# A change to a kernel

A Trainium2 kernel in raw Bass. Each change is traced through the code before it is run; then its result is given, and at the end why.

## The inputs

From the reference program:

~~~python
D_MODEL = 1024
BATCH = 1
SEQ = 512
DEPTH = 1
CHUNK = 64
EPS = 1e-6
D_MIX = D_MODEL
CONV_K = 4
SSD_HEADS = 8
SSD_HEAD_DIM = 64
SSD_DIM = SSD_HEADS * SSD_HEAD_DIM
SSD_GROUPS = 2
SSD_STATE = 128
SSD_CONV_DIM = SSD_DIM + 2 * SSD_GROUPS * SSD_STATE
ATT_HEADS = 4
ATT_KV_HEADS = 2
ATT_HEAD_DIM = 64
ATT_DIM = ATT_HEADS * ATT_HEAD_DIM
ATT_KV_DIM = ATT_KV_HEADS * ATT_HEAD_DIM
WINDOW = 128
WIN_CHUNKS = WINDOW // CHUNK
GDN_HEADS = 4
GDN_HEAD_K = 64
GDN_HEAD_V = 64
GDN_KDIM = GDN_HEADS * GDN_HEAD_K
GDN_DIM = GDN_HEADS * GDN_HEAD_V
GDN_CONV_DIM = 2 * GDN_KDIM + GDN_DIM
FF = ((8 * D_MODEL // 3 + 255) // 256) * 256
IN_SIZES = (ATT_DIM, ATT_KV_DIM, ATT_KV_DIM,
            SSD_DIM, SSD_CONV_DIM, SSD_HEADS,
            GDN_CONV_DIM, GDN_DIM, GDN_HEADS, GDN_HEADS)
IN_COLS = sum(IN_SIZES)
DEPTH_2 = 2
HEAD_DIM = 64
H_A = 8
KV_RANK = 128
H_IDX = 8
D_IDX = 64
TOPK_MAX = 256
H_B = 8
Q_BLOCK = 128
N_BUCKETS = 32
T5_MAX_DIST = 128
G_C = 8
CHUNK_2 = 128
def setup_inputs(seed=0):
    out = dict(first_inputs(seed))
    for name, value in second_inputs(seed + 1).items():
        if name != "x":
            out[name + "_2"] = value
    return out
def setup_inputs(seed=0):
    import zlib
    import numpy as np
    out = dict(_drawn_inputs(seed))
    spreads = {}
    factors = {'attn_sinks': 7.189, 'ssd_conv_b': 3.073, 'od_sgu_g_2': 8.0, 'od_sgu_b_2': 3.572}
    for name, (base, spread) in spreads.items():
        noise = np.random.default_rng([zlib.crc32(name.encode()), seed]).standard_normal(out[name].shape)
        drawn = base * np.exp(spread * noise) if base else spread * noise
        out[name] = __import__('jax').numpy.asarray(drawn.astype(out[name].dtype))
    for name, factor in factors.items():
        out[name] = (out[name] * factor).astype(out[name].dtype)
    return out
~~~

## The kernel

This version passes the check below. Parts that the changes do not touch are left out, as marked.

~~~python
import math
from contextlib import ExitStack
import numpy as np
import concourse.bass as bass
from concourse import mybir
ALU = mybir.AluOpType
ACT = mybir.ActivationFunctionType
F32 = mybir.dt.float32
F32R = mybir.dt.float32r
AXX = mybir.AxisListType.X
NEG = -1.0e30
TAKEN = -3.0e38
# ... lines 13 to 93 left out
C_CONV = ((67, 89), (115, 137))
DOWN = (39, 89, 137)
AFTER_DOWN = (51, 52, 101, 102)
# ... lines 97 to 103 stand in the diff
class Line:
    def __init__(self, sem, by=1):
        self.sem, self.by, self.place, self.n, self.known = sem, by, {}, 0, False
    def one(self, *name):
        self.n += 1
        if name:
            assert self.known or name not in self.place, name
            assert not self.known or self.place[name] == self.n, name
            self.place[name] = self.n
        return self.sem, self.by
    def at(self, *name):
        if not name:
            return self.last()
        return self, self.by * self.place[name] if self.known else 0
# ... lines 118 to 131 left out
    def wait_ge(self, line, value):
        if value > self.seen.get(id(line), 0):
            self.e.wait_ge(line.sem, value)
            self.seen[id(line)] = value
# ... lines 136 to 157 left out
    at, ready = {n: 0 for n in chains}, {n: 0.0 for n in chains}
# ... lines 159 to 182 left out
def run(steps):
    for _ in steps:
        pass
# ... lines 186 to 197 left out
def build(nc, ins, out):
# ... lines 199 to 207 left out
    with ctx:
        names = [0]
        base = (nc.sbuf_base + 63) // 64 * 64
        def at(name, offset, shape, dt=F32):
            names[0] += 1
            return nc.alloc_sbuf_tensor_at(f"{name}_{names[0]}", shape, dt, offset=base + offset)
# ... lines 214 to 232 left out
        raw = [R0("raw", [128, 2048]) for _ in range(2)]
        wH = [R0("wH", [128, 2048], F32R) for _ in range(2)]
        wL = [R0("wL", [128, 2048], F32R) for _ in range(2)]
        XRES = up(R0.at)
# ... lines 237 to 243 left out
        rows = [R0("rows", [128, 1024]) for _ in range(2)]
        st = R0("st", [128, 64])
        BIG = up(R0.at)
        ps = [ctx.enter_context(nc.psum_tensor(f"ps{i}", [128, 512], F32)) for i in range(8)]
# ... lines 248 to 279 left out
        S = R("S", [128, 4, 256])
# ... lines 281 to 301 left out
        qkv, kb, qe, knT, kbT, qnT, Dg, XT, X, P1, uu2, wT, XTf, og, ogz, Sg, vn = ([] for _ in range(17))
# ... lines 303 to 337 left out
        R.at = up(R.at)
# ... lines 339 to 342 left out
        JUNK = up(R.at)
# ... lines 344 to 347 left out
        scaled_f = at("scaled_f", XRES + 16384, [128, 8, 512])
        parts_f = at("parts_f", XRES + 32768, [128, 8, 512])
        junk_f = at("junk_f", JUNK, [128, 4, 128])[:, :, :]
# ... lines 351 to 413 left out
        def q4v(t):
            return t.rearrange("p (n c) -> p n c", n=4)
# ... lines 416 to 428 left out
        def spread(name, lo=0, hi=1):
            return ins[name][lo:hi, :].partition_broadcast(128).rearrange("p a n -> p (a n)")
        def halves_of(c):
            n = chunk_width(plan[c])
            k = plan[c][3]
            cut = n // k * ((k + 1) // 2)
            return slice(0, cut), slice(cut, n)
# ... lines 436 to 445 left out
        landed = [Line(sem(f"weights_landed{r}"), 16) for r in range(2)]
        landed_extra = [Line(sem(f"weights_landed_extra{r}"), 16) for r in range(2)]
        prod = Line(sem("product_done"))
        cast = Line(sem("high_half_done"))
        low_dve, low_pool = Line(sem("low_half_done_dve")), Line(sem("low_half_done_pool"))
        turned_pe, turned_hi, turned_lo = Line(sem("turned")), Line(sem("turned_high")), Line(sem("turned_low"))
        D = {n: Line(sem("dma_" + n), 16) for n in (
            "x0", "x1", "x2", "x3", "cols", "pm", "ident", "U", "brow", "lev", "abias", "ssd_nw", "gain", "oneh", "rb", "u_out", "u_rows", "staged", "stored",
            "row", "x_again", "ones_q", "ones_k", "CM", "wuk", "wuv", "far", "near", "cum_q", "cum_k", "sgg", "sgw", "sgb", "out")}
        pre, ev, gate, att, ssd, gdn0, gdn1, sums, mix, res, ffn, even, idx, unit, lat, odd, sgu, ln, dn = stages = [
            Marks(sem, n) for n in ("pre", "evac", "gate", "att", "ssd", "gdn0", "gdn1", "sums", "mix", "res", "ffn", "even", "index",
                                    "unit", "latent", "odd", "sgu", "norm", "down")]
        gdn = (gdn0, gdn1)
        lines = [*landed, *landed_extra, prod, cast, low_dve, low_pool, turned_pe, turned_hi, turned_lo, *D.values()]
        for m in stages:
            lines += m.lines()
        def low(c):
# ... lines 463 to 472 stand in the diff
        raw_landed = (landed[1], landed[0], *landed_extra)
# ... lines 474 to 482 left out
        def w_source(v):
            o = 1024 * (v % 2)
# ... lines 485 to 491 stand in the diff
        def part(i, h):
            return parts_f[:, 4 * h:4 * h + 4, 128 * i:128 * i + 128]
        def whole(t, i):
            return t[:, :, 128 * i:128 * i + 128]
        def q8v(t):
            return t.rearrange("p (n c) -> p n c", n=8)
        def w_half(t, v):
            return t[v % 4 // 2][:, 1024 * (v % 2):1024 * (v % 2) + 1024]
# ... lines 500 to 503 left out
        def half_free(n, v):
            if v < 4:
                return dn.pe.at(n, "done", 9) if v < 2 else dn.pe.at(n, "P5", 1)
            return dn.pe.at(n, "P4", 1) if v in (8, 9) else dn.pe.at(n, "done", 7 + v)
        def pe_program(e):
            w = Waits(e)
            bank = [[] for _ in range(8)]
            def clear(*ids):
                for b in ids:
# ... lines 513 to 518 stand in the diff
                return e.matmul(o, lo, m_hi, start=False, stop=end)
            def feat(c, banks, tag, emptied):
                H, L = weights(c)
                for t in range(tiles_of(c)):
                    b, s = banks[t], slice(128 * t, 128 * t + 128)
# ... lines 524 to 535 left out
            def feat_lead(c, tag, emptied, between):
                for pair in range(2):
                    cs = slice(256 * pair, 256 * pair + 256)
# ... lines 539 to 593 left out
                    m.then_inc(*turned_pe.one(tag, i, j))
                    bank[b] = [turned_lo.at(tag, i, j)]
# ... lines 596 to 602 stand in the diff
                    for p in ("P1", "P6", "P7", "P5"):
                        a, b, ready = first[p]
                        ns = slice(512 * b, 512 * b + 512)
                        w.wait_ge(*dn.dve.at(n, "alo", q))
                        w.wait_ge(*dn.dve.at(n, ready, q))
                        for j in range(2):
                            if q == 0:
                                clear(banks[p][j])
                            ms = slice(256 * a + 128 * j, 256 * a + 128 * j + 128)
                            m = three(ps[banks[p][j]][:, :], agH[r][:, ms], agL[r][:, ms], wH[r][:, ns], wL[r][:, ns], q == 0, q == 10)
# ... lines 613 to 615 left out
                        m.then_inc(*dn.pe.one(n, "done", q))
                for j in range(2):
# ... lines 618 to 624 stand in the diff
                def part_b(v, p, kk, j, start, end):
# ... lines 626 to 631 stand in the diff
                    for kk in range(2):
                        for j in range(2):
                            if v == 0 and kk == 0:
                                clear(banks["P4"][j])
                            m = part_b(v, "P4", kk, j, v == 0 and kk == 0, False)
                    m.then_inc(*dn.pe.one(n, "done", 11 + v))
                for j in range(2):
                    for v, kk in ((4, 0), (4, 1), (5, 0)):
                        ready_b(v)
                        m = part_b(v, "P4", kk, j, False, v == 5)
                    m.then_inc(*dn.pe.one(n, "P4", j))
                    bank[banks["P4"][j]] = [dn.dve.at(n, "P4", j)]
                for v in range(6, 13):
                    ready_b(v)
                    for p in ("P2", "P3"):
# ... lines 647 to 669 stand in the diff
            turn_first(0)
            turn_first(1)
# ... lines 672 to 950 left out
            def scaled(tag, h):
# ... lines 952 to 1080 left out
            def ln_stage(n, a, b, sH, sL, ready, turns=True, early={}):
                def emptied(h):
                    return lambda i: [ln.dve.at(n, "add", i, h)]
                def turn_ln(i):
                    turn_x(("ln", n), i, [ln.dve.at(n, "x", i)])
                def first_two():
                    turn_ln(0)
                    turn_ln(1)
                run(tok(a, False, sH, sL, ready, [0, 1, 2, 3], emptied(0), {}, early))
                run(tok(b, True, sH, sL, ready, [4, 5, 6, 7], emptied(1),
                        {(3, 0): first_two, (3, 1): lambda: turn_ln(2)} if turns else {}))
                return lambda: turn_ln(3)
            def conv_ffn(n, turn3):
                c0, tag = C_CONV[n][0], ("ln", 2 * n)
# ... lines 1095 to 1139 left out
        def ffn_start():
            return [turned_pe.at("xn", 3, 1), res.dve.at("xn", 3), D["u_out"].at()]
        def even_start():
            return [dn.pe.at(0, "P3", 1), res.dve.at("f", "x", 1)]
        def conv_start(n):
            return [sgu.dve.at("lo", 7)] if n else [turned_pe.at("mix", 3, 0)]
        PAIR = (7, 5)
# ... lines 1147 to 1153 stand in the diff
            return {"first": [], "xn": [prod.at(16, i)], "res": [], ("ln", 0): [prod.at(66, i)],
                    ("ln", 1): [], ("ln", 2): [prod.at(114, i)]}[tag]
        def tok_side(chunks, tail, split, on_end, between={}, early={}):
            for parts, order, first, end in tok_groups(plan, chunks, tail):
# ... lines 1158 to 1171 left out
        def feat_side(c, split, on_tile, middle=None, when=4):
            split(c)
            split(c + 1)
            for t in range(tiles_of(c)):
                for k in range(7):
                    if k == when and middle:
                        middle()
                    yield
                on_tile(t)
                yield
# ... lines 1182 to 1196 left out
        def act_program(e):
            w = Waits(e)
            split_done = set()
# ... lines 1200 to 1207 left out
            def high_outer(n, k):
                src, hi, _ = outer(k)
# ... lines 1210 to 1215 left out
            def down(n, turn_tile, finish):
                for q in range(1, 11):
                    high_a(n, q)
                    if q > 1:
                        high_outer(n, q - 2)
                high_b(n, 0)
                high_b(n, 1)
                for j in range(2):
                    w.wait_ge(*dn.pe.at(n, "P1", j))
                    e.activation(part(j, 0), q4v(ps[4 + j][:, :]), ACT.Copy).then_inc(*dn.act.one(n, "P1", j))
                high_outer(n, 9)
                high_b(n, 2)
                high_b(n, 3)
                high_outer(n, 10)
                for v in range(4, 9):
                    high_b(n, v)
                finish(2)
                high_b(n, 9)
                high_b(n, 10)
                finish(3)
                high_b(n, 11)
                high_b(n, 12)
                high_b(n, 13)
                turn_tile(2)
                high_b(n, 14)
# ... lines 1241 to 1249 stand in the diff
                    return
                split_done.add(c)
                if plan[c][3] in (0, 11):
# ... lines 1253 to 1264 stand in the diff
                    w.wait_ge(*turned_pe.at(tag, i, j))
                    for p in turn_free(tag, i):
                        w.wait_ge(*p)
                    e.activation(hH[:, 4 * j:4 * j + 4, 128 * i:128 * i + 128], ht(b), ACT.Copy).then_inc(*turned_hi.one(tag, i, j))
            def deviation_first(i):
                w.wait_ge(*D[f"x{i}"].at())
                e.activation(xn0[:, i, :], x[:, i, :], ACT.Square, accum_out=st[:, i:1 + i]).then_inc(*pre.act.one("sq", i))
                w.wait_ge(*pre.act.at("sq", i))
                w.wait_ge(*D["cols"].at())
                e.activation(st[:, 4 + i:5 + i], st[:, i:1 + i], ACT.Sqrt, bias=col("eps6"), scale=1.0 / 1024).then_inc(*pre.act.one("sd", i))
            w.wait_ge(*pre.dve.at("ones"))
            e.activation(st[:, 63:64], ones[:, 0:1], ACT.Sqrt).then_inc(*pre.act.one())
# ... lines 1277 to 1286 left out
            def small(i):
                w.wait_ge(*prod.at(1, i))
                e.activation(vtm[:, i, :], ps[i][:, 0:128], ACT.Copy).then_inc(*ev.act.one("v", i))
# ... lines 1290 to 1488 left out
            e.activation(uu[:, :], ps[7][0:8, 0:384], ACT.Copy, scale=-1.0).then_inc(*res.act.one("table"))
# ... lines 1490 to 1495 left out
            def ffn_tile(c, b0):
                def on_tile(t):
                    s = c % 2
                    if t == 0:
# ... lines 1500 to 1502 left out
                        if c >= C_UP + 2:
                            w.wait_ge(*ffn.dve.at("a", c - 2))
                        e.activation(ft[s][:, :], ps[b0][:, :], ACT.Silu).then_inc(*ffn.act.one("g", c))
                return on_tile
            lead_side(C_UP, split, lambda n, t: ffn_tile(C_UP + n, 2 * n)(t), last_turn)
            for m in range(2, 22):
                run(feat_side(C_UP + m, split, ffn_tile(C_UP + m, 2 * (m % 2))))
            def f_end(i):
                for h in (0, 1) if i < 2 else (1, 0):
# ... lines 1512 to 1518 stand in the diff
                def on_end(i):
# ... lines 1520 to 1522 left out
                    e.activation(vb[:, i, 256 * half:256 * half + 256], ps[i % 2][:, 0:256], ACT.Copy).then_inc(*even.act.one("vb", i, half))
# ... lines 1524 to 1526 left out
            def even_tile(c):
                def on_tile(t):
# ... lines 1529 to 1531 left out
                    if c < C_KI:
                        j = 2 * (c - C_QI) + t
                        e.activation(qiT[j][:, :], ps[t][:, :], ACT.Copy, scale=0.125).then_inc(*even.act.one("qi", j))
                    elif c == C_KI:
                        e.activation((kiT if t else ckvT)[:, :], ps[t][:, :], ACT.Copy).then_inc(*even.act.one("ki" if t else "ckv"))
                    elif c < C_QA:
                        h = 2 * (c - C_QK)
                        if t == 0:
                            e.activation(QB[0:64, h, :], ps[t][0:64, :], ACT.Copy, scale=-0.125).then_inc(*even.act.one("QB", h))
                        else:
                            e.activation(KB[0:64, h, :], ps[t][0:64, :], ACT.Copy).then_inc(*even.act.one("KB", h))
# ... lines 1543 to 1621 left out
            def ln_stage(n, a, b, turns=True, early={}):
                def ln_end(i):
                    w.wait_ge(*ln.dve.at(n, "mv", i))
                    e.activation(st[:, 56 + i:57 + i], st[:, 49 + 2 * i:50 + 2 * i], ACT.Sqrt, bias=col("eps5")).then_inc(*ln.act.one(n, "sd", i))
                def first_two():
                    turn(("ln", n), 0)
                    turn(("ln", n), 1)
                run(tok_side(a, False, split, lambda i: None, {}, early))
                run(tok_side(b, True, split, ln_end, {(3, 0): first_two, (3, 1): lambda: turn(("ln", n), 2)} if turns else {}))
                return lambda: turn(("ln", n), 3)
# ... lines 1632 to 1648 left out
            def conv_ffn(n, turn3):
                c0 = C_CONV[n][0]
# ... lines 1651 to 1708 left out
        def dve_program(e):
            w = Waits(e)
            split_done = set()
            def low_a(n, q):
# ... lines 1713 to 1715 left out
                for name, cs in (("w01", slice(0, 1024)), ("w23", slice(1024, 2048))):
                    w.wait_ge(*dn.act.at(n, name, q))
                    e.tensor_tensor(wL[r][:, cs], src[:, cs], wH[r][:, cs].bitcast(F32), ALU.subtract).then_inc(*dn.dve.one(n, name, q))
            def low_outer(n, k):
                src, hi, lo = outer(k)
                w.wait_ge(*dn.act.at(n, "bhi", k))
                e.tensor_tensor(lo, src, hi.bitcast(F32), ALU.subtract).then_inc(*dn.dve.one(n, "blo", k))
            def low_b(n, v):
                w.wait_ge(*dn.act.at(n, "whi", v))
                e.tensor_tensor(w_view(wL, v), w_source(v), w_view(wH, v).bitcast(F32), ALU.subtract).then_inc(*dn.dve.one(n, "wlo", v))
            def down(n, turn_tile, add_last, finish):
# ... lines 1727 to 1730 left out
                def partial(name, j, bank, o, a):
                    w.wait_ge(*dn.pe.at(n, bank[0], j))
                    e.tensor_tensor(o, a, q4v(ps[bank[1] + j][:, :]), ALU.add).then_inc(*dn.dve.one(n, name, j))
                def second(j):
                    w.wait_ge(*dn.act.at(n, "P1", j))
                    partial("P6", j, ("P6", 6), part(j, 1), part(j, 0))
                def third(j):
                    w.wait_ge(*dn.dve.at(n, "P6", j))
                    partial("P7", j, ("P7", 0), part(2 + j, 0), part(j, 1))
# ... lines 1740 to 1746 stand in the diff
                second(0)
                second(1)
# ... lines 1749 to 1753 left out
                low_b(n, 3)
                fifth(1)
# ... lines 1756 to 1766 stand in the diff
                    low_b(n, v)
                turn_tile(2)
                low_b(n, 14)
                low_b(n, 15)
# ... lines 1771 to 1779 stand in the diff
                split_done.add(c)
                if plan[c][3] in (0, 11):
                    if c in DOWN:
                        low_a(DOWN.index(c), 0)
# ... lines 1784 to 1793 stand in the diff
                    o = (slice(None), slice(4 * j, 4 * j + 4), slice(128 * i, 128 * i + 128))
                    w.wait_ge(*turned_hi.at(tag, i, j))
                    e.tensor_tensor(hL[o], ht(b), hH[o].bitcast(F32), ALU.subtract).then_inc(*turned_lo.one(tag, i, j))
            e.memset(ones[:, :], 1.0).then_inc(*pre.dve.one("ones"))
            def scale_first(i):
                w.wait_ge(*pre.act.at("sd", i))
                e.reciprocal(st[:, 8 + i:9 + i], st[:, 4 + i:5 + i]).then_inc(*pre.dve.one("rs", i))
                w.wait_ge(*pre.dve.at("rs", i))
                w.wait_ge(*D["pm"].at())
                e.scalar_tensor_tensor(xn0[:, i, :], x[:, i, :], st[:, 8 + i:9 + i], rows[0][:, :], ALU.mult, ALU.mult).then_inc(*pre.dve.one("xn", i))
# ... lines 1804 to 1869 left out
                e.tensor_copy(csum, ps[7][:, 0:48]).then_inc(*gate.dve.one("cs"))
# ... lines 1871 to 2069 left out
                e.tensor_reduce(r[:, :, 0, :], hd(qeT[p][:, :, :]), AXX, ALU.add).then_inc(*gdn[p].dve.one("ms"))
# ... lines 2071 to 2109 left out
                e.tensor_tensor(tmp[i][:, hs], ps[4 * h + i][:, :], rows[0][:, hs], ALU.mult).then_inc(*res.dve.one(tag, "scaled", i, h))
# ... lines 2111 to 2140 left out
            def ffn_tile(c, b0):
                def on_tile(t):
# ... lines 2143 to 2146 left out
                    w.wait_ge(*ffn.act.at("g", c))
                    e.tensor_tensor(branch(c - C_UP), ft[s][:, :], ps[b0 + 1][:, :], ALU.mult).then_inc(*ffn.dve.one("a", c))
                return on_tile
            lead_side(C_UP, split, lambda n, t: ffn_tile(C_UP + n, 2 * n)(t), last_turn)
# ... lines 2151 to 2163 stand in the diff
                if i > 1 or h:
                    w.wait_ge(*res.act.at("f", "sq", i, 0 if i > 1 else 1))
                    e.tensor_tensor(st[:, 24 + i:25 + i], st[:, 16 + 2 * i:17 + 2 * i], st[:, 17 + 2 * i:18 + 2 * i], ALU.add).then_inc(*res.dve.one("f", "sum", i))
            def finish_f(i):
                w.wait_ge(*res.act.at("f", "sd", i))
                e.reciprocal(st[:, 32 + i:33 + i], st[:, 28 + i:29 + i]).then_inc(*res.dve.one("f", "rs", i))
                w.wait_ge(*res.dve.at("f", "rs", i))
                w.wait_ge(*res.dve.at("f", "scaled", i, 1 if i < 2 else 0))
                e.scalar_tensor_tensor(q8v(x[:, i, :]), whole(scaled_f, i), st[:, 32 + i:33 + i], q8v(x[:, i, :]), ALU.mult, ALU.add).then_inc(*res.dve.one("f", "x", i))
# ... lines 2173 to 2277 left out
            def ln_stage(n, a, b, turns=True, early={}):
                def half(i, h):
                    xv, at_ = x[:, i, 512 * h:512 * h + 512], 12 * i + 6 * h
                    w.wait_ge(*prod.at((a, b)[h][-1], i))
                    e.scalar_tensor_tensor(xv, xv, ALPHA, ps[4 * h + i][:, :], ALU.mult, ALU.add).then_inc(*ln.dve.one(n, "add", i, h))
                    w.wait_ge(*ln.dve.at(n, "add", i, h))
                    e.bn_stats(st[:, at_:at_ + 6], xv).then_inc(*ln.dve.one(n, "st", i, h))
                def ln_end(i):
                    half(i, 1)
                    mv, rs = st[:, 48 + 2 * i:50 + 2 * i], st[:, 60 + i:61 + i]
                    w.wait_ge(*ln.dve.at(n, "st", i, 1))
                    e.bn_aggr(mv, st[:, 12 * i:12 * i + 12].rearrange("p (h c) -> p h c", h=2)).then_inc(*ln.dve.one(n, "mv", i))
                    w.wait_ge(*ln.dve.at(n, "mv", i))
                    w.wait_ge(*D["row"].at(n, "g"))
                    e.scalar_tensor_tensor(x[:, i, :], x[:, i, :], mv[:, 0:1], rows[0][:, :], ALU.subtract, ALU.mult).then_inc(*ln.dve.one())
                    w.wait_ge(*ln.act.at(n, "sd", i))
                    e.reciprocal(rs, st[:, 56 + i:57 + i]).then_inc(*ln.dve.one())
                    w.wait_ge(*ln.dve.now())
                    w.wait_ge(*D["row"].at(n, "b"))
                    e.scalar_tensor_tensor(x[:, i, :], x[:, i, :], rs, rows[1][:, :], ALU.mult, ALU.add).then_inc(*ln.dve.one(n, "x", i))
                def first_two():
                    turn(("ln", n), 0)
                    turn(("ln", n), 1)
                run(tok_side(a, False, split, lambda i: half(i, 0), {}, early))
                run(tok_side(b, True, split, ln_end, {(3, 0): first_two, (3, 1): lambda: turn(("ln", n), 2)} if turns else {}))
                return lambda: turn(("ln", n), 3)
            def conv_tile(n, c, b0):
                def on_tile(t):
# ... lines 2306 to 2309 left out
                    w.wait_ge(*ffn.act.at("y", c, t))
                    for d in range(1, 3):
                        if d > 1:
                            w.wait_ge(*ffn.dve.now())
                        e.scalar_tensor_tensor(y[:, d:512], ps[b0 + t][:, 0:512 - d], cols[:, column + 2 - d:column + 3 - d], y[:, d:512],
                                               ALU.mult, ALU.add).then_inc(*(ffn.dve.one("conv", c, t) if d == 2 else ffn.dve.one()))
                    if t == 1:
                        w.wait_ge(*ffn.dve.at("conv", c, 1))
                        w.wait_ge(*ffn.act.at("g", c))
                        for p in conv_start(n) if mt < 2 else []:
                            w.wait_ge(*p)
                        e.tensor_tensor(branch(mt), ft[s - 1][:, :], y[:, :], ALU.mult).then_inc(*ffn.dve.one("a", c))
                return on_tile
            def conv_ffn(n, turn3):
                c0 = C_CONV[n][0]
                lead_side(c0, split, lambda j, t: conv_tile(n, c0 + j, 2 * j)(t), turn3)
                for m in range(2, 22):
                    run(feat_side(c0 + m, split, conv_tile(n, c0 + m, 2 * (m % 2))))
            turn3 = ln_stage(0, [63, 64], [65, 66], True, {i: lambda i=i: turn("mix", i, (0,), 4 + i) for i in range(4)})
            conv_ffn(0, turn3)
            def stats_ln(n, i, h):
                at_ = 12 * i + 6 * h
                e.bn_stats(st[:, at_:at_ + 6], x[:, i, 512 * h:512 * h + 512]).then_inc(*ln.dve.one(n, "st", i, h))
# ... lines 2333 to 2342 stand in the diff
                    stats_ln(n, i, h)
                    if i > 1 or h:
                        w.wait_ge(*ln.dve.at(n, "st", i, h))
                        e.bn_aggr(st[:, 48 + 2 * i:50 + 2 * i], st[:, 12 * i:12 * i + 12].rearrange("p (h c) -> p h c", h=2)).then_inc(*ln.dve.one(n, "mv", i))
                return add
            def finish_ln(n):
                def finish(i):
                    mv, rs = st[:, 48 + 2 * i:50 + 2 * i], st[:, 60 + i:61 + i]
                    w.wait_ge(*ln.dve.at(n, "mv", i))
                    w.wait_ge(*D["row"].at(n, "g"))
                    e.scalar_tensor_tensor(x[:, i, :], x[:, i, :], mv[:, 0:1], rows[0][:, :], ALU.subtract, ALU.mult).then_inc(*ln.dve.one())
                    w.wait_ge(*ln.act.at(n, "sd", i))
                    e.reciprocal(rs, st[:, 56 + i:57 + i]).then_inc(*ln.dve.one())
                    w.wait_ge(*ln.dve.now())
                    w.wait_ge(*D["row"].at(n, "b"))
                    e.scalar_tensor_tensor(x[:, i, :], x[:, i, :], rs, rows[1][:, :], ALU.mult, ALU.add).then_inc(*ln.dve.one(n, "x", i))
# ... lines 2359 to 2362 left out
            def low_last():
                if later:
                    k = later.pop()
                    w.wait_ge(*sgu.act.at("hi", k))
                    e.tensor_tensor(oL[:, k, :], (uT[k] if k < 4 else od[k - 4])[:, :], oH[:, k, :].bitcast(F32), ALU.subtract).then_inc(*sgu.dve.one("lo", k))
# ... lines 2368 to 2400 left out
            def norm_v():
                for k in range(5):
# ... lines 2403 to 2412 left out
                    if k:
# ... lines 2414 to 2417 left out
                        e.tensor_tensor(v1[:, i, :], v1[:, i, :], sgg[:, :], ALU.mult).then_inc(*odd.dve.one("scaled", i))
# ... lines 2419 to 2434 left out
            turn3 = ln_stage(2, [111, 112], [113, 114])
            conv_ffn(1, turn3)
            down(2, lambda i: None, add_ln(3, 2), finish_ln(3))
        def pool_program(e):
            w = Waits(e)
            split_done = set()
# ... lines 2441 to 2446 stand in the diff
                    else:
                        w.wait_ge(*dn.pool.at(n, "S3", k))
# ... lines 2449 to 2456 stand in the diff
                e.tensor_tensor(b22, b22, b12, ALU.subtract).then_inc(*dn.pool.one(n, "T3", q))
                w.wait_ge(*dn.pool.at(n, "T3", q))
                e.tensor_tensor(b12, b12, b11, ALU.subtract).then_inc(*dn.pool.one(n, "T1", q))
                w.wait_ge(*dn.pool.at(n, "T1", q))
                e.tensor_tensor(b11, b22, b11, ALU.add).then_inc(*dn.pool.one(n, "T2", q))
                w.wait_ge(*dn.pool.at(n, "T2", q))
                e.tensor_tensor(b21, b21, b11, ALU.subtract).then_inc(*dn.pool.one(n, "T4", q))
            def down(n):
                for k in range(11):
                    w.wait_ge(*dn.dve.at(n, "alo", k))
                    w.wait_ge(*dn.pool.at(n, "S1", k))
                    e.tensor_tensor(aR[:, k, 768:1024], aR[:, k, 1024:1280], aR[:, k, 768:1024], ALU.subtract).then_inc(*dn.pool.one(n, "S4", k))
# ... lines 2469 to 2476 stand in the diff
                    add_x(i)
            def split(c):
                if c not in BY_POOL or c in split_done:
                    return
                split_done.add(c)
                r = c % 2
                if c == C_Z + 2:
                    w.wait_ge(*sums.dve.at("zy", 3))
                if c == C_UP + 1:
                    w.wait_ge(*res.dve.at("xn", 2))
                for h, cs in enumerate(halves_of(c)):
                    w.wait_ge(*cast.at(c, h))
                    e.tensor_tensor(wL[r][:, cs], raw[r][:, cs], wH[r][:, cs].bitcast(F32), ALU.subtract).then_inc(*low_pool.one(c, h))
            def none(*_):
# ... lines 2491 to 2644 left out
        def sp_program(e):
            w = Waits(e)
            split_done = set()
            def blocks(n, q, c0, c1):
                o = offs[DOWN[n]] + q * 128 * 2048
                return ins["wbig"][o:o + 128 * 2048].rearrange("(p n) -> p n", p=128)[:, c0:c1]
            def stage(n, q):
# ... lines 2652 to 2658 stand in the diff
                w.wait_ge(*dn.pool.at(n, "T4", q))
# ... lines 2660 to 2675 stand in the diff
            def load_a(n, q):
                if q < 2:
                    w.wait_ge(*low(DOWN[n] - 2 + q).at(DOWN[n] - 2 + q, 1))
                elif q == 2:
                    w.wait_ge(*ffn.dve.at("a", DOWN[n] - 1))
# ... lines 2681 to 2686 left out
            def load_b(n, r):
                w.wait_ge(*(dn.dve.at(n, "w23", 7 + r) if r < 4 else dn.dve.at(n, "wlo", (1, 3, 5, 7, 9)[r - 4])))
# ... lines 2689 to 2692 left out
                else:
                    ks, o = range(2 * r - 6, min(2 * r - 4, 11)), 1024
# ... lines 2695 to 2703 stand in the diff
                    load(DOWN[n] + 12)
                    load(DOWN[n] + 13)
            def load(c):
                n, r = chunk_width(plan[c]), c % 2
                if plan[c][3] in (0, 11):
                    if c - 1 in DOWN or c in DOWN:
                        load_a(DOWN.index(c if c in DOWN else c - 1), 0 if c in DOWN else 1)
                    return
                if c in AFTER_DOWN:
                    w.wait_ge(*dn.dve.at(0 if c < 60 else 1, "wlo", 11 if c in (51, 101) else 13))
                elif c >= 2:
                    w.wait_ge(*low(c - 2).at(c - 2, 1))
                e.dma_start(raw[r][:, 0:n], ins["wbig"][offs[c]:offs[c + 1]].rearrange("(p n) -> p n", p=128)).then_inc(*landed[r].one(c))
            def split(c):
                if c in split_done or c + 2 >= len(plan) or plan[c][3] in (0, 11):
                    return
                split_done.add(c)
                load(c + 2)
            def none(*_):
# ... lines 2723 to 2768 left out
            e.dma_start(rows[1][:, :], spread("rows", 11, 12)).then_inc(*D["gain"].one())
            e.dma_start(oneh[:, :], ins["oneh"]).then_inc(*D["oneh"].one())
            e.dma_start(rb[:, :], ins["rel_bias_2"]).then_inc(*D["rb"].one())
            e.dma_start(rows[0][:, :], spread("rows", 0, 1)).then_inc(*D["row"].one("m"))
# ... lines 2773 to 2775 left out
            run(tok_side([15, 16], True, split, none))
            def near_rows(m):
                if m == 1:
                    w.wait_ge(*D["u_out"].at())
                if m in (5, 8, 11, 14):
                    h = 2 * (m - 5) // 3
# ... lines 2782 to 2790 stand in the diff
            e.dma_start(KB[65:66, :, :], ins["ones"].rearrange("p (h n) -> p h n", h=8)).then_inc(*D["ones_k"].one())
            e.dma_start(CM[:, :], ins["causal"]).then_inc(*D["CM"].one())
            e.dma_start(wuk[:, :, :], ins["wuk"].rearrange("p (a r) -> p a r", a=4)).then_inc(*D["wuk"].one())
            e.dma_start(wuv[:, :, :], ins["wuv"].rearrange("p (a r) -> p a r", a=8)).then_inc(*D["wuv"].one())
            e.dma_start(far[:, :], spread("rel_bias_2", 31, 32)).then_inc(*D["far"].one())
# ... lines 2796 to 2808 left out
            def index():
# ... lines 2810 to 2814 left out
                yield
                for _ in range(EVEN_ORDER.count("I") - 3):
# ... lines 2817 to 2830 stand in the diff
                up(n + 1, C_CONV[n][0])
            ln_stage(0, [63, 64], [65, 66])
            conv_ffn(0)
            ln_stage(1, (), ())
            w.wait_ge(*odd_start()[0])
            e.dma_start(sgg[:, :], spread("sgg")).then_inc(*D["sgg"].one())
# ... lines 2837 to 2948 left out
~~~

## The check

Each version is built for the chip and then run in the instruction-level simulator with its race detector on. The run must end, and the outputs must be finite and agree with the reference within bounds. A version can fail by a data race, a semaphore race, a deadlock, NaN or inf, wrong values, a read of memory that it has not written, or a refusal by the build. The simulator fills memory that was never written with NaN and refuses most reads of bytes that still belong to an earlier tile.

## Change 1, to the kernel above

~~~diff
--- before.py
+++ after.py
@@ -97,7 +97,7 @@
 HI_FIRST = (2, 3, 0, 1)
 C_V, C_GC, C_U, C_GB, C_ODD_OUT = 101, 103, 107, 109, 111
 BY_TOKEN = {0, 1, *range(11, 17), *range(39, 52), 56, *range(63, 67), *range(89, 103), *range(111, 115), *range(137, 149)}
-BY_POOL = {1} | set(range(3, 19)) | set(range(51, 69)) | {101, 102} | set(range(111, 117))
+BY_POOL = {1} | set(range(3, 19)) | set(range(52, 69)) | {102} | set(range(111, 117))
 IN_TILES = [("g", 0), ("g", 1), ("g", 2), ("q", 0), ("q", 1), ("k", 0), ("g", 3), ("g", 4), ("g", 5)]
 IN_TILES += [("x", j) for j in (4, 5, 6, 7, 0, 1, 2, 3)]
 TURN_BANKS = ((0, 1), (2, 4), (5, 6), (3, 7))
@@ -463,10 +463,10 @@
             return low_pool if c in BY_POOL else low_dve
         def chunk_done(c):
             return prod.at(c, tile_order(c)[3] if c in BY_TOKEN else tiles_of(c) - 1)
-        def ring_free(c):
+        def ring_free(c, h):
             if c in AFTER_DOWN:
                 n = 0 if c < 60 else 1
-                return dn.pe.at(n, "done", 26) if c in (51, 101) else dn.pe.at(n, "P3", 1)
+                return dn.pe.at(n, "done", 26 + h) if c in (51, 101) else dn.pe.at(n, "P3", 1)
             return chunk_done(c - 2)
         A_RAW = (0, 1, 2, 3, 0, 1, 2, 3, 0, 1, 2)
         B_RAW = (3, 0, 1, 2, 3, 0, 1, 2, 3)
@@ -485,7 +485,7 @@
             return raw_ring[B_RAW[b_load(v)]][:, o:o + 512 * (1 if v == 5 else 2)]
         def turn_bank(tag, i, j):
             if tag in ("res", ("ln", 1)):
-                return ((4, 5), (6, 7), (2, 3), (4, 5))[i][j]
+                return ((6, 7), (4, 5), (0, 1), (6, 7))[i][j]
             return TURN_BANKS[i][j]
         def branch(m):
             return aR[:, m, 256:768] if m < 11 else aR[:, m - 11, 1024:1536]
@@ -513,6 +513,10 @@
                     for p in bank[b]:
                         w.wait_ge(*p)
                     bank[b] = []
+            def three_more(o, hi, lo, m_hi, m_lo, end):
+                e.matmul(o, hi, m_hi, start=False, stop=False, skip_group_check=True)
+                e.matmul(o, hi, m_lo, start=False, stop=False, skip_group_check=True)
+                return e.matmul(o, lo, m_hi, start=False, stop=end, skip_group_check=True)
             def three(o, hi, lo, m_hi, m_lo, first, end):
                 e.matmul(o, hi, m_hi, start=first, stop=False)
                 e.matmul(o, hi, m_lo, start=False, stop=False)
@@ -596,7 +600,7 @@
             def of_turn(tag):
                 return lambda k, i: [turned_lo.at(tag, i, k // 4)]
             def down(n, turn_tile):
-                banks = {"P1": (4, 5), "P5": (2, 3), "P7": (0, 1), "P6": (6, 7), "P4": (4, 5), "P2": (6, 7), "P3": (0, 1)}
+                banks = {"P1": (4, 5), "P5": (2, 3), "P7": (0, 1), "P6": (6, 7), "P4": (6, 7), "P2": (4, 5), "P3": (2, 3)}
                 first = {"P1": (1, 0, "w01"), "P6": (3, 1, "w01"), "P7": (2, 3, "w23"), "P5": (0, 2, "w23")}
                 for q in range(11):
                     r = (q + 1) % 2
@@ -618,7 +622,7 @@
                     bank[banks["P1"][j]] = [dn.act.at(n, "P1", j)]
                     bank[banks["P6"][j]] = [dn.dve.at(n, "P6", j)]
                     bank[banks["P7"][j]] = [dn.dve.at(n, "P7", j)]
-                    bank[banks["P5"][j]] = [dn.dve.at(n, "P5", j)]
+                    bank[banks["P5"][j]] = [dn.dve.at(n, "C22", j)]
                 def ready_b(v):
                     w.wait_ge(*dn.dve.at(n, "wlo", v))
                     w.wait_ge(*dn.dve.at(n, "blo", B_KS[v][-1]))
@@ -626,6 +630,8 @@
                     b, a = {"P4": (kk, 2), "P2": (1, 1), "P3": (0, 0)}[p]
                     ms, ns = slice(256 * a + 128 * j, 256 * a + 128 * j + 128), slice(512 * b, 512 * b + 512)
                     _, hi, lo = outer(B_KS[v][kk])
+                    if p != "P4":
+                        return three_more(ps[banks[p][j]][:, :], hi[:, ms], lo[:, ms], w_half(wH, v)[:, ns], w_half(wL, v)[:, ns], end)
                     return three(ps[banks[p][j]][:, :], hi[:, ms], lo[:, ms], w_half(wH, v)[:, ns], w_half(wL, v)[:, ns], start, end)
                 for v in range(4):
                     ready_b(v)
@@ -647,23 +653,24 @@
                         for j in range(2):
                             if v == 6:
                                 clear(banks[p][j])
-                            m = part_b(v, p, 0, j, v == 6, False)
+                            m = part_b(v, p, 0, j, False, False)
                     m.then_inc(*dn.pe.one(n, "done", 11 + v))
                     if v == 9:
                         turn_tile(2)
                     if v == 11:
                         turn_tile(3)
                 for j in range(2):
-                    for vs in ((13, 14), (15, 16)) if j == 0 else ((14, 15), (13, 16)):
-                        for p in ("P2", "P3"):
-                            for v in vs:
-                                ready_b(v)
-                                m = part_b(v, p, 0, j, False, v == 16)
-                            if j == 1 and vs == (14, 15) and p == "P3":
-                                m.then_inc(*dn.pe.one(n, "done", 26))
-                            if v == 16:
-                                m.then_inc(*dn.pe.one(n, p, j))
-                    bank[banks["P2"][j]] = [dn.dve.at(n, "P2", j)]
+                    if j:
+                        for v in (14, 15):
+                            for p in ("P2", "P3"):
+                                m = part_b(v, p, 0, j, False, False)
+                            m.then_inc(*dn.pe.one(n, "done", 12 + v))
+                    for p in ("P2", "P3"):
+                        for v in (13, 16) if j else (13, 14, 15, 16):
+                            ready_b(v)
+                            m = part_b(v, p, 0, j, False, v == 16)
+                        m.then_inc(*dn.pe.one(n, p, j))
+                    bank[banks["P2"][j]] = [dn.dve.at(n, "P2", j)] if n else [res.act.at("f", "sq", j, 0), res.dve.at("f", "scaled", j, 0)]
                     bank[banks["P3"][j]] = [dn.dve.at(n, "P3", j)]
             def turn_first(i):
                 turn("first", i, xn0[:, i, :], [pre.dve.at("xn", i)])
@@ -1147,7 +1154,11 @@
         def odd_start():
             return [dn.pe.at(1, "P3", 1)]
         def half_done(n, i, h):
-            return dn.dve.at(n, ("P2", "P3")[h] if i < 2 else ("P4", "C22")[h], i % 2)
+            if i < 2 and h == 0:
+                return dn.pe.at(n, "P2", i)
+            return dn.dve.at(n, "P3" if i < 2 else ("P4", "C22")[h], i % 2)
+        def branch_half(i, h):
+            return q4v(ps[4 + i][:, :]) if i < 2 and h == 0 else part(i, h)
         def turn_free(tag, i):
             if tag == "mix":
                 return [prod.at(62, 1)]
@@ -1241,9 +1252,12 @@
                 high_b(n, 15)
                 turn_tile(3)
                 high_b(n, 16)
+                if n < 2:
+                    split_done.add(DOWN[n] + 12)
+                    high_half(DOWN[n] + 12, 0)
                 finish(0)
                 if n < 2:
-                    split(DOWN[n] + 12)
+                    high_half(DOWN[n] + 12, 1)
                 finish(1)
             def split(c):
                 if c >= len(plan) or c in split_done:
@@ -1253,12 +1267,14 @@
                     if c in DOWN:
                         high_a(DOWN.index(c), 0)
                     return
-                r = c % 2
-                for h, cs in enumerate(halves_of(c)):
-                    w.wait_ge(*landed[r].at(c))
-                    if c >= 2:
-                        w.wait_ge(*ring_free(c))
-                    e.activation(wH[r][:, cs], raw[r][:, cs], ACT.Copy).then_inc(*cast.one(c, h))
+                for h in range(2):
+                    high_half(c, h)
+            def high_half(c, h):
+                r, cs = c % 2, halves_of(c)[h]
+                w.wait_ge(*landed[r].at(c))
+                if c >= 2:
+                    w.wait_ge(*ring_free(c, h))
+                e.activation(wH[r][:, cs], raw[r][:, cs], ACT.Copy).then_inc(*cast.one(c, h))
             def turn(tag, i, halves=(0, 1), at_bank=None):
                 for j in halves:
                     b = turn_bank(tag, i, j) if at_bank is None else at_bank
@@ -1512,7 +1528,7 @@
                     a = 16 + 2 * i + h
                     w.wait_ge(*half_done(0, i, h))
                     w.wait_ge(*res.act.now())
-                    e.activation(junk_f, part(i, h), ACT.Square, accum_out=st[:, a:a + 1]).then_inc(*res.act.one("f", "sq", i, h))
+                    e.activation(junk_f, branch_half(i, h), ACT.Square, accum_out=st[:, a:a + 1]).then_inc(*res.act.one("f", "sq", i, h))
                 deviation("f", i)
             down(0, lambda i: turn("res", i), f_end)
             def vb_end(half):
@@ -1740,7 +1756,6 @@
                 def fifth(j):
                     w.wait_ge(*dn.dve.at(n, "P7", j))
                     partial("C22", j, ("P5", 2), part(2 + j, 1), part(2 + j, 0))
-                    partial("P5", j, ("P5", 2), part(j, 1), part(j, 1))
                 low_outer(n, 8)
                 low_b(n, 0)
                 low_b(n, 1)
@@ -1756,11 +1771,11 @@
                 low_outer(n, 10)
                 for v in range(4, 8):
                     low_b(n, v)
-                add_last(2, 0, "P4", 4)
+                add_last(2, 0, "P4", 6)
                 low_b(n, 8)
                 finish(2)
                 low_b(n, 9)
-                add_last(3, 0, "P4", 4)
+                add_last(3, 0, "P4", 6)
                 low_b(n, 10)
                 finish(3)
                 for v in range(11, 14):
@@ -1771,9 +1786,14 @@
                 turn_tile(3)
                 low_b(n, 16)
                 for i in range(2):
-                    add_last(i, 0, "P2", 6)
-                    add_last(i, 1, "P3", 0)
+                    add_last(i, 0, "P2", 4)
+                    add_last(i, 1, "P3", 2)
+                    if n < 2 and i == 0:
+                        split_done.add(DOWN[n] + 12)
+                        low_half(DOWN[n] + 12, 0)
                     finish(i)
+                    if n < 2 and i == 0:
+                        low_half(DOWN[n] + 12, 1)
             def split(c):
                 if c >= len(plan) or c in split_done:
                     return
@@ -1784,10 +1804,12 @@
                     return
                 if c in BY_POOL:
                     return
-                r = c % 2
-                for h, cs in enumerate(halves_of(c)):
-                    w.wait_ge(*cast.at(c, h))
-                    e.tensor_tensor(wL[r][:, cs], raw[r][:, cs], wH[r][:, cs].bitcast(F32), ALU.subtract).then_inc(*low_dve.one(c, h))
+                for h in range(2):
+                    low_half(c, h)
+            def low_half(c, h):
+                r, cs = c % 2, halves_of(c)[h]
+                w.wait_ge(*cast.at(c, h))
+                e.tensor_tensor(wL[r][:, cs], raw[r][:, cs], wH[r][:, cs].bitcast(F32), ALU.subtract).then_inc(*low_dve.one(c, h))
             def turn(tag, i, halves=(0, 1), at_bank=None):
                 for j in halves:
                     b = turn_bank(tag, i, j) if at_bank is None else at_bank
@@ -2151,13 +2173,14 @@
             for m in range(2, 22):
                 run(feat_side(C_UP + m, split, ffn_tile(C_UP + m, 2 * (m % 2))))
             def scale_f(i, h):
-                w.wait_ge(*half_done(0, i, h))
+                w.wait_ge(*(res.act.at("f", "sq", i, 0) if i < 2 and h == 0 else half_done(0, i, h)))
                 w.wait_ge(*D["row"].at("f"))
-                e.tensor_tensor(whole(scaled_f, i)[:, 4 * h:4 * h + 4, :], part(i, h), q4v(rows[0][:, 512 * h:512 * h + 512]), ALU.mult).then_inc(*res.dve.one("f", "scaled", i, h))
+                e.tensor_tensor(whole(scaled_f, i)[:, 4 * h:4 * h + 4, :], branch_half(i, h), q4v(rows[0][:, 512 * h:512 * h + 512]), ALU.mult).then_inc(*res.dve.one("f", "scaled", i, h))
             def add_f(i, h, name, bank):
                 w.wait_ge(*dn.pe.at(0, name, i % 2))
-                w.wait_ge(*(dn.dve.at(0, "C22", i - 2) if i > 1 else dn.dve.at(0, "P5", i)))
-                e.tensor_tensor(part(i, h), part(i, h), q4v(ps[bank + i % 2][:, :]), ALU.add).then_inc(*dn.dve.one(0, name, i % 2))
+                if i > 1 or h:
+                    w.wait_ge(*dn.dve.at(0, "C22", i % 2))
+                    e.tensor_tensor(part(i, h), part(i, h), q4v(ps[bank + i % 2][:, :]), ALU.add).then_inc(*dn.dve.one(0, name, i % 2))
                 if i > 1:
                     scale_f(i, 1)
                 scale_f(i, h)
@@ -2333,10 +2356,10 @@
             def add_ln(n, d):
                 def add(i, h, name, bank):
                     xv = x[:, i, 512 * h:512 * h + 512]
-                    w.wait_ge(*dn.pool.at(d, "x", i, 1))
                     if i > 1:
+                        w.wait_ge(*dn.pool.at(d, "x", i, 1))
                         stats_ln(n, i, 1)
-                    w.wait_ge(*dn.pool.at(d, "x", i, 0))
+                    w.wait_ge(*(dn.pool.at(d, "x", i, h) if i > 1 or h else ffn.act.at("x", d - 1, i)))
                     w.wait_ge(*dn.pe.at(d, name, i % 2))
                     e.tensor_tensor(xv, xv, ps[bank + i % 2][:, :], ALU.add).then_inc(*dn.dve.one(d, name, i % 2))
                     w.wait_ge(*dn.dve.at(d, name, i % 2))
@@ -2441,6 +2464,8 @@
             def branch_sums(n, c0):
                 for m in range(22):
                     k = m % 11
+                    if m % 2 == 0:
+                        weight_sums(n, m // 2)
                     w.wait_ge(*ffn.dve.at("a", c0 + m))
                     if m < 11:
                         e.tensor_tensor(aR[:, k, 512:768], aR[:, k, 256:512], aR[:, k, 512:768], ALU.subtract).then_inc(*dn.pool.one(n, "S3", k))
@@ -2449,8 +2474,6 @@
                         e.tensor_tensor(aR[:, k, 768:1024], aR[:, k, 1280:1536], aR[:, k, 512:768], ALU.subtract).then_inc(*dn.pool.one(n, "S2", k))
                         w.wait_ge(*dn.pool.at(n, "S2", k))
                         e.tensor_tensor(aR[:, k, 0:256], aR[:, k, 768:1024], aR[:, k, 256:512], ALU.add).then_inc(*dn.pool.one(n, "S1", k))
-                    if m % 2 == 0:
-                        weight_sums(n, m // 2)
             def weight_sums(n, q):
                 b11, b12, b22, b21 = (extra0[:, 512 * j:512 * j + 512] for j in range(4))
                 w.wait_ge(*D["staged"].at(n, q))
@@ -2469,8 +2492,8 @@
                 def add_x(i):
                     if n:
                         w.wait_ge(*ffn.act.at("x", n - 1, i))
-                        w.wait_ge(*(dn.dve.at(n, "C22", i - 2) if i > 1 else dn.dve.at(n, "wlo", 8 + 2 * i)))
-                        for h in (1, 0):
+                        w.wait_ge(*(dn.dve.at(n, "C22", i - 2) if i > 1 else dn.dve.at(n, "wlo", 12 + i)))
+                        for h in (1, 0) if i > 1 else (1,):
                             xv = x[:, i, 512 * h:512 * h + 512]
                             e.tensor_tensor(q4v(xv), q4v(xv), part(i, h), ALU.add).then_inc(*dn.pool.one(n, "x", i, h))
                 for i in HI_FIRST:
@@ -2652,7 +2675,7 @@
                 if q:
                     w.wait_ge(*D["stored"].at(n, q - 1))
                 else:
-                    for p in conv_start(n - 1) if n else ffn_start():
+                    for p in [*(conv_start(n - 1) if n else ffn_start()), chunk_done(DOWN[n] - 23)]:
                         w.wait_ge(*p)
                 e.dma_start(extra0[:, :], blocks(n, q, 0, 2048)).then_inc(*D["staged"].one(n, q))
             def store(n, q):
@@ -2660,16 +2683,15 @@
                 e.dma_start(w_sums[n, q], extra0[:, :]).then_inc(*D["stored"].one(n, q))
             def up(n, c0, extra=None):
                 split(c0)
-                split(c0 + 1)
                 stage(n, 0)
                 lead_side(c0, split, none, none)
                 if extra:
                     extra(1)
                 for m in range(2, 22):
-                    run(feat_side(c0 + m, split, none))
                     if m % 2 == 0:
                         store(n, m // 2 - 1)
                         stage(n, m // 2)
+                    run(feat_side(c0 + m, split, none))
                     if extra:
                         extra(m)
                 store(n, 10)
@@ -2695,9 +2717,11 @@
                     src = ins["wbig"][offs[DOWN[n]]:offs[DOWN[n] + 1]].rearrange("(k p n) -> p k n", k=11, p=128)[:, :, 1024:2048]
                 o = raw_ring[B_RAW[r]][:, 0:o * len(ks)].rearrange("p (k n) -> p k n", n=o)
                 e.dma_start(o, src[:, ks[0]:ks[-1] + 1, :]).then_inc(*line.one("b", n, r))
-            def down(n):
+            def down(n, load_rows):
                 for q in range(2, 11):
                     load_a(n, q)
+                    if q == 5:
+                        load_rows()
                 for r in range(9):
                     load_b(n, r)
                 if n < 2:
@@ -2782,9 +2806,10 @@
                     e.dma_start(bass.AP(u_rows.tensor, h * 128 * 385, [[128 * 385, 2], [385, 128], [1, 384]]),
                                 bass.AP(u_dram.tensor, h * 384, [[384, 2], [0, 128], [1, 384]])).then_inc(*D["u_rows"].one())
             up(0, C_UP, near_rows)
-            w.wait_ge(*ffn.dve.at("a", 38))
-            e.dma_start(rows[0][:, :], spread("rows", 1, 2)).then_inc(*D["row"].one("f"))
-            down(0)
+            def row_f():
+                w.wait_ge(*ffn.dve.at("a", 38))
+                e.dma_start(rows[0][:, :], spread("rows", 1, 2)).then_inc(*D["row"].one("f"))
+            down(0, row_f)
             for p in even_start():
                 w.wait_ge(*p)
             e.dma_start(QB[64:65, :, :], ins["ones"].rearrange("p (h n) -> p h n", h=8)).then_inc(*D["ones_q"].one())
@@ -2817,14 +2842,16 @@
                     yield
                 yield "done"
             walk(EVEN_ORDER, F=dense_even(), I=index(), A=idle(EVEN_ORDER, "A"))
-            def ln_stage(n, a, b):
+            def ln_rows(n):
                 for p in [ln.dve.at(n - 1, "x", 1 if n == 2 else 3)] if n else [unit.pe.at("turn", 63), unit.act.at("exp", 63)]:
                     w.wait_ge(*p)
                 e.dma_start(rows[0][:, :], spread("rows", 2 + n, 3 + n)).then_inc(*D["row"].one(n, "g"))
                 e.dma_start(rows[1][:, :], spread("rows", 6 + n, 7 + n)).then_inc(*D["row"].one(n, "b"))
+            def ln_stage(n, a, b):
                 if n in (1, 3):
-                    down(n // 2 + 1)
+                    down(n // 2 + 1, lambda: ln_rows(n))
                     return
+                ln_rows(n)
                 run(tok_side(a, False, split, none))
                 run(tok_side(b, True, split, none))
             def conv_ffn(n):
~~~

### Trace

1. Hunks in order.
 - `BY_POOL` loses 51 and 101.
 - `ring_free` takes `h`, giving `done` 26+h.
 - Turn banks for "res" and ("ln",1) become (6,7),(4,5),(0,1),(6,7).
 - `three_more` is added, with start always False.
 - Down banks: P4 to 6,7; P2 to 4,5; P3 to 2,3. P2 and P3 continue on P1 and P5.
 - The PE tail loop is reordered and increments `done` 26 and 27.
 - `half_done` and `branch_half` read banks 4,5.
 - ACT and DVE split chunk 51/101 by halves inside `down`.
 - The DVE "P5" partial is removed.
 - `scale_f`, `add_f`, `add_ln` and Pool `add_x` get new waits.
 - `weight_sums` moves ahead of the branch wait.
 - SP `stage`, `up` and the row loads are reordered.

2. Algebra. Before, part(j,0)=P1 and P2 was added to it. Now bank 4+j still holds P1 and `three_more` adds P2, giving P1+P2. Before, part(j,1)=P1+P6+P5 and then +P3. Now part(j,1)=P1+P6 and bank 2+j holds P5+P3. C22 is still part(2+j,0)+P5, read before P3 begins. The sums match.

3. Are the written bits still set in banks 4,5,2,3? P1 and P5 start at q=0 over all 512 columns. P4 starts only in 6,7. `turn_tile(2)` at v=9 uses banks 0,1 and `turn_tile(3)` at v=11 uses 6,7. The Trainium skill's PSUM page confines a start's clearing to its own bank and quadrants, and says a matmul without it adds where the bit is set. ACT and DVE reads do not change the bits. Accumulation holds.

4. Bank guards. At v=6 `clear(banks[p][j])` covers 4,5 and 2,3: bank 4+j waits `dn.act` "P1" j, and bank 2+j waits `dn.dve` "C22" j, its last reader since the P5 partial is gone. P4 at v=0 clears 6+j on `dn.dve` "P6". Turn 2 clears banks 0,1 on "P7". Turn 3 clears 6,7 on "P4" j, and `add_last(2,0,"P4",6)` and `add_last(3,0,"P4",6)` read exactly those banks. No stale bank number is left in the printed calls.

5. After down 0, who reads bank 4? ACT's `activation(junk_f, branch_half(i, h)...)` waits `dn.pe` "P2" i. DVE `scale_f(i,0)` waits `res.act` "f","sq",i,0, so the two readers never overlap. PE's next clear lists both `sq` and `scaled`. While ACT and DVE read bank 4, PE is in banks 5 and 3. Operands are 4×128 against 4×128, with one PSUM input on DVE. `dn.dve` "P2" is not marked for n=0, and the printed PE line uses it only `if n`.

6. Tail coverage. For j=0, P2 takes v=13,14,15,16, then P3 the same. For j=1, v=14 does P2,P3 then `done` 26; v=15 does P2,P3 then `done` 27; then v=13,16 for P2 and for P3. Each product sees every v once. The missing `ready_b` for 14,15 at j=1 is closed by j=0, which already waited on the same PE queue.

7. Does chunk 51 overwrite live weights? v=14 gives 14%4//2=1 and column 0: wH[1][0:1024]. v=15 gives wH[1][1024:2048]. v=13 and 16 sit in wH[0]. Chunk 51 has r=1. With 2048 columns and an even k, `halves_of` cuts at 1024, so half 0 matches v=14 (26) and half 1 matches v=15 (27). The plan lines are left out; `vb` halves of 256 suggest 8×256 for chunk 51, which cuts at 1024. Chunk 101's shape is not shown. DVE `low_half` waits `cast`, which itself followed `done`, so wL is covered too.

8. Deadlock around the split. ACT issues `high_b(n,16)`, then `high_half(51,0)`, needing load 51 (SP waits wlo 11) and `done` 26. PE reaches 26 after wlo 16, which DVE issues before `add_last(0,...)`. DVE then waits `sq(0,0)`, which ACT issues next in `finish(0)`. `sq(0,1)` needs DVE "P3" 0, and DVE issues that after scaling (0,0). The DVE sum precedes `low_half(51,0)`. Then DVE `finish` needs ACT `sd`, and `low_half(51,1)` needs `cast` half 1 after `done` 27, for which PE has no clear in its way. No cycle. `low(51)` is now low_dve, so the raw reload and PE wait follow the real writer.

9. n=1,2. Pool adds only part(i,1) for i<2, after wlo 12+i, which DVE issues after "C22" and hence after "P6". DVE for (i,0) waits `ffn.act` "x" directly, the wait Pool used to carry, then adds bank 4+i. For (i,1) it waits `dn.pool` "x",i,1. For i>1 both Pool waits remain. DVE work before wlo 12 needs only Pool x(2) and x(3), which rest on C22 and come first in `HI_FIRST`. No circle.

10. In-place `add_f(i,1)`: the new wait on "C22" i follows "P7" i, the last reader of part(i,1). Ordered.

11. SP `up`. Dropping the early `split(c0+1)` drops a wait on low(c0+1,1), which carried `chunk_done(c0-1)` through the cast. DOWN−23 gives 16, 66 and 114, exactly c0−1, so `chunk_done(DOWN[n] - 23)` restores it. Stage waits need PE chunks up to c0 at most, whose loads are already issued.

12. Store before loads: at m=2, store 0 needs T4(0), and Pool now runs that first, needing only `staged` 0. At m=4, T4(1) follows branch c0+1, while loads are issued through c0+6. At m=20, T4(9) follows a(c0+17). Progress holds. extra0 reuse stays on stage→T4→stored→stage.

13. Rows. `row_f` keeps its wait on `a` 38. `ln_rows` keeps `ln.dve` "x" and comes after load_a(5). No DVE step needed for load_a 2..5 waits on the rows, and the order of increments on the row semaphore is kept.

14. No fault appears in the printed lines. The riskiest new access is P2/P3 accumulating onto banks already read out. It is closed by `[dn.dve.at(n, "C22", j)]`, by the act "P1" wait, and by turns kept in banks 0,1,6,7. Residual risk lies in the plan's cut widths and in left-out callers. The forecast is a pass.

Verdict before the run: it passes the check (chance of passing: 80 in 100).

### Result

The version passed the check. It also gave the right result on a Trainium2 chip.

## Why change 1 passed

A near version failed with a data race:

~~~text
RaceCondition: Single-core race (core 0)
WRITE(extra0_130_178) without proper synchronization with prior op READ(oL_195_243) which is PE instruction #7024, but this WRITE is only synchronized with PE instructions through #6999. The current op is SDMA packets on HWDGE queue of SP (qSPDynamicHW) engines 0,1,2,3,4,5,6,7,8,9,10,11,12,13,14,15 (#245 on engine 0).
Prior Instruction I-14964 :  PE Matmult out=[dt.float32@ps7_set:[[512, 128], [1, 512]]] in=[dt.float32r@wH_4_52_set+1024:[[2048, 128], [1, 512]], dt.float32r@oL_195_243_set+3456:[[4096, 128], [1, 128]]] start_tensor_calc=False stop_tensor_calc=False tile_size=(128, 128) tile_position=(0, 0) 
[cut]
~~~

From that version to this one:

~~~diff
--- before.py
+++ after.py
@@ -2676,5 +2676,5 @@
                     w.wait_ge(*D["stored"].at(n, q - 1))
                 else:
-                    for p in conv_start(n - 1) if n else ffn_start():
+                    for p in [*(conv_start(n - 1) if n else ffn_start()), chunk_done(DOWN[n] - 23)]:
                         w.wait_ge(*p)
                 e.dma_start(extra0[:, :], blocks(n, q, 0, 2048)).then_inc(*D["staged"].one(n, q))
~~~

The easiest place to break is the first staging DMA into `extra0`. The `up` hunk drops SP's early `split(c0 + 1)`. That call ran `load(c0 + 3)`, which waits on `low(c0 + 1)`; the low half follows the cast, and the cast waits for `chunk_done(c0 - 1)`. The DMA was therefore ordered after the last PE reads of the preceding stage.

The remaining `split(c0)` reaches only `chunk_done(c0 - 2)` by the same chain. For n=2, `conv_start(1)` waits for `sgu.dve.at("lo", 7)`, which shows that `oL` was written, not that PE finished reading it. The near version had only these waits. Its message names exactly this: `WRITE(extra0...)` against `READ(oL...)` by PE #7024, ordered only through #6999. The output ps7 and the `oL` operand at offset 3456 (6·512 + 384, so k=6, tile 3) likely make it a matmul of chunk 114; the lines that divide k between chunks 113 and 114 are left out.

The passing line adds `chunk_done(DOWN[n] - 23)`: chunks 16, 66 and 114 for DOWN 39, 89 and 137, each c0−1. The deciding rule, from the message, is that a DMA write must be ordered after earlier engine reads of the same bytes. The new stage-before-split order adds no later hazard, since each stage still waits for the previous store.

The trace in hindsight. Step 11 decided it: it found the wait lost with `split(c0+1)` and recounted 16, 66, 114. On step 5: after P2 for j=0, PE first runs P3 for j=0 in bank 2, then j=1 in banks 5 and 3; bank 4 is free of PE writes. Step 14 ranks the PSUM accumulation as riskiest, while the near version broke at `extra0`. Step 7 rests on unprinted widths for chunks 51 and 101, and step 11's claim about loads already issued rests on the left-out lines of `tok_side`; the passing run settles both for the simulator, and the chip run gave the right result.

To carry over. When a prefetch or split call is moved or removed, follow the whole chain of waits it carried and check that a DMA into reused SBUF still follows the last reader of the old bytes, not only their writer.
